# A change to a kernel

A Trainium2 kernel in Tile for eight cores. Each change is traced through the code before it is run; then its result is given, and at the end why.

## The inputs

From the reference program:

~~~python
D_MODEL = 1024
BATCH = 1
SEQ = 512
DEPTH = 2
CHUNK = 64
N_A_LAYERS = DEPTH // 2
N_B_LAYERS = DEPTH - N_A_LAYERS
EPS = 1e-6
SGU_BLOCK = 128
SGU_WIDTH = 2 * D_MODEL
SGU_GROUPS = 8
SGU_GROUP_DIM = SGU_WIDTH // SGU_GROUPS
N_HEADS = 16
HEAD_DIM = D_MODEL // N_HEADS
Q_BLOCK = 128
N_GROUPS = 4
EXPERTS_PER_GROUP = 8
N_EXPERTS = N_GROUPS * EXPERTS_PER_GROUP
TOP_K = 2
D_EXPERT = D_MODEL // 2
EXPERT_BLOCK = 128
kernel_name = "yoco_gmlp_fox_hmoe_trunk"
_drawn_inputs = setup_float32
def setup_float32(seed: int = 0) -> dict:
    key = jax.random.key(0)
    ks = jax.random.split(key, 32)
    def nrm(k, shape, scale):
        return jax.random.normal(k, shape, jnp.float32) * scale
    def gain(k, shape):
        return 1.0 + 0.02 * jax.random.normal(k, shape, jnp.float32)
    NA, NB, L = N_A_LAYERS, N_B_LAYERS, DEPTH
    return {
        "x": nrm(ks[0], (BATCH, SEQ, D_MODEL), 1.0),
        "a_norm": gain(ks[1], (NA, D_MODEL)),
        "a_w_in": nrm(ks[2], (NA, D_MODEL, 2 * SGU_WIDTH), D_MODEL ** -0.5),
        "a_b_in": nrm(ks[3], (NA, 2 * SGU_WIDTH), 0.01),
        "a_v_norm": gain(ks[4], (NA, SGU_WIDTH)),
        "a_w_s": nrm(ks[5], (NA, SGU_GROUPS, SGU_BLOCK, SGU_BLOCK), SGU_BLOCK ** -0.5),
        "a_b_s": gain(ks[6], (NA, SGU_GROUPS, SGU_BLOCK)),
        "a_w_out": nrm(ks[7], (NA, SGU_WIDTH, D_MODEL), SGU_WIDTH ** -0.5),
        "kv_norm": gain(ks[8], (D_MODEL,)),
        "kv_w": nrm(ks[9], (D_MODEL, 2 * D_MODEL + N_HEADS), D_MODEL ** -0.5),
        "kv_b_f": nrm(ks[10], (N_HEADS,), 0.01),
        "k_norm": gain(ks[11], (HEAD_DIM,)),
        "b_norm": gain(ks[12], (NB, D_MODEL)),
        "b_w_qg": nrm(ks[13], (NB, D_MODEL, 2 * D_MODEL), D_MODEL ** -0.5),
        "q_norm": gain(ks[14], (NB, HEAD_DIM)),
        "b_w_out": nrm(ks[15], (NB, D_MODEL, D_MODEL), D_MODEL ** -0.5),
        "m_norm": gain(ks[16], (L, D_MODEL)),
        "m_w_group": nrm(ks[17], (L, D_MODEL, N_GROUPS), D_MODEL ** -0.5),
        "m_b_group": nrm(ks[18], (L, N_GROUPS), 0.01),
        "m_w_expert": nrm(ks[19], (L, D_MODEL, N_EXPERTS), D_MODEL ** -0.5),
        "m_b_expert": nrm(ks[20], (L, N_EXPERTS), 0.01),
        "m_w1": nrm(ks[21], (L, N_EXPERTS, D_MODEL, D_EXPERT), D_MODEL ** -0.5),
        "m_w3": nrm(ks[22], (L, N_EXPERTS, D_MODEL, D_EXPERT), D_MODEL ** -0.5),
        "m_w2": nrm(ks[23], (L, N_EXPERTS, D_EXPERT, D_MODEL), D_EXPERT ** -0.5),
    }
def setup_float32(seed=0):
    import zlib
    import numpy as np
    out = dict(_drawn_inputs(seed))
    spreads = {}
    factors = {'a_b_in': 2.969,
     'kv_norm': 3.213,
     'kv_b_f': 8.0,
     'k_norm': 8.0,
     'b_norm': 4.08,
     'q_norm': 5.244,
     'm_b_group': 3.181,
     'm_b_expert': 3.165}
    for name, (base, spread) in spreads.items():
        noise = np.random.default_rng([zlib.crc32(name.encode()), seed]).standard_normal(out[name].shape)
        drawn = base * np.exp(spread * noise) if base else spread * noise
        out[name] = __import__('jax').numpy.asarray(drawn.astype(out[name].dtype))
    for name, factor in factors.items():
        out[name] = (out[name] * factor).astype(out[name].dtype)
    return out
def setup_inputs():
    return {k: jnp.asarray(v).astype(jnp.bfloat16) for k, v in setup_float32(0).items()}
~~~

## The kernel

This version passes the check below. Parts that the changes do not touch are left out, as marked.

~~~python
import concourse.tile as tile
import concourse.bass as bass
from concourse import mybir
from concourse.masks import make_identity
F32 = mybir.dt.float32
BF = mybir.dt.bfloat16
F16 = mybir.dt.float16
I32 = mybir.dt.int32
U32 = mybir.dt.uint32
ALU = mybir.AluOpType
ACT = mybir.ActivationFunctionType
AX = mybir.AxisListType
RG = [list(range(8))]
C = 80
EPS = 1e-6
def input_shard_spec():
    s = ("core_a", "core_b", "hbm")
    return {
        "m_w1": (None, s, None, None),
        "m_w3": (None, s, None, None),
        "m_w2": (None, s, None, None),
        "a_w_s": (None, s, None, None),
        "a_b_s": (None, s, None),
        "a_v_norm": (None, s),
    }
def kernel(tc, ins, outs):
    nc = tc.nc
    V, S, G, T, SP = nc.vector, nc.scalar, nc.gpsimd, nc.tensor, nc.sync
# ... lines 29 to 32 left out
    with es:
# ... lines 34 to 36 left out
        ps = es.enter_context(tc.psum_pool(name="ps", bufs=8))
        per = es.enter_context(tc.sbuf_pool(name="per", bufs=1))
        def psum(name, dt=F32):
            return ps.tile([128, 2048 // (4 if dt == F32 else 2)], dt, name=name, tag="ps")
        def a2a(dst, src, pattern, kind="rearrange"):
            with tc.collective(replica_groups=RG, shared_outs=[dst], sems=1) as cc:
                (recv,) = cc.sems
                inc = cc.remote_dma_broadcast_einops(dst, src, remote_sem=recv, **{kind: pattern})
                cc.wait_inc(recv, inc, acquire=[dst])
        phA = tc.sbuf_pool(name="phA", bufs=1)
        pa = phA.__enter__()
        x_sb = pa.tile([128, 4, 1024], BF, name="x_sb")
        VR = cst.tile([8, 128], BF, name="VR")
        S.dma_start(out=VR[:], in_=ins["a_norm"][0].rearrange("(a p) -> a p", p=128))
# ... lines 51 to 53 left out
        VL = cst.tile([34, 128], BF, name="VL")
        def rows(eng, t, r0, src, n):
            eng.dma_start(out=t[r0:r0 + n, :], in_=src.rearrange("(a p) -> a p", p=128))
        BR = cst.tile([1, 640], BF, name="BR")
        BL = cst.tile([1, 80], BF, name="BL")
        V.memset(BL[:], -1e30)
        win = pa.tile([128, 8, 512], BF, name="win")
        wi = ins["a_w_in"][0].rearrange("(a p) f -> p a f", p=128)
        SP.dma_start(out=win[:, :, 256:512], in_=wi[:, :, bass.ds(pid * 256 + 2048, 256)])
        VU = cst.tile([2, 128], BF, name="VU")
        SP.dma_start(out=VU[:], in_=ins["a_b_in"][0, bass.ds(pid * 256, 256)].rearrange("(a p) -> a p", p=128))
        SP.dma_start(out=BR[:, 0:256], in_=ins["a_b_in"][0:1, bass.ds(pid * 256 + 2048, 256)])
        S.dma_start(out=BR[:, 256:384], in_=ins["a_b_s"][0, 0:1, :])
        S.dma_start(out=BR[:, 384:640], in_=ins["a_v_norm"][0:1, :])
        SP.dma_start(out=win[:, :, 0:256], in_=wi[:, :, bass.ds(pid * 256, 256)])
        ws_sb = pa.tile([128, 128], BF, name="ws_sb")
        S.dma_start(out=ws_sb[:], in_=ins["a_w_s"][0, 0])
        xo = per.tile([128, 512], BF, name="xo")
        for n in range(2):
            SP.dma_start(out=xo[n * 64:(n + 1) * 64, :], in_=ins["x"][0, bass.ds(pid * 64, 64), n * 512:(n + 1) * 512])
        awo = [pa.tile([128, 8, 1024], BF, name=f"awo{h}") for h in range(2)]
        def load_awo(h):
            SP.dma_start(out=awo[h][:], in_=ins["a_w_out"][0, h * 1024:(h + 1) * 1024, :].rearrange("(a p) f -> p a f", p=128))
        load_awo(0)
        def gate(dst, src):
            G.tensor_copy(dst, src)
        def alloc_expert(l, e, pool):
            return dict(w1=pool.tile([128, 8, 512], BF, name=f"w1_{l}_{e}", tag="w1"),
                        w3=pool.tile([128, 8, 512], BF, name=f"w3_{l}_{e}", tag="w3"),
                        w2=pool.tile([128, 4, 1024], BF, name=f"w2_{l}_{e}", tag="w2"), l=l, e=e)
        def load_w(W, which, src=None, lo=0.0, hi=1.0):
            w = W[which]
            na = w.shape[1]
            aa = slice(int(lo * na), int(hi * na))
            if src is not None:
                gate(w[0:1, aa.start, 0:1], src)
            SP.dma_start(out=w[:, aa], in_=ins["m_" + which][W["l"], W["e"]].rearrange("(a p) f -> p a f", p=128)[:, aa])
        wall = per.tile([128, 8, 528], F16, name="wall")
# ... lines 92 to 96 left out
        def load_attn(wk_raw, wq_raw):
            SP.dma_start(out=wk_raw[:, :, 0:128], in_=kvv[:, :, bass.ds(pid * 128, 128)])
            SP.dma_start(out=wk_raw[:, :, 128:256], in_=kvv[:, :, bass.ds(pid * 128 + 1024, 128)])
            SP.dma_start(out=wk_raw[:, :, 256:272], in_=kvv[:, :, 2048:2064])
            SP.dma_start(out=wq_raw[:, :, 0:128], in_=qgv[:, :, bass.ds(pid * 128, 128)])
            SP.dma_start(out=wq_raw[:, :, 128:256], in_=qgv[:, :, bass.ds(pid * 128 + 1024, 128)])
        idf = cst.tile([128, 128], F32, name="idf")
        ones_f = cst.tile([128, 128], F32, name="ones_f")
        V.memset(ones_f[:], 1.0)
        G.affine_select(out=idf[:], in_=ones_f[:], pattern=[[-1, 128]], compare_op=ALU.is_equal, fill=0.0, base=0, channel_multiplier=1)
        jk = cst.tile([128, 512], BF, name="jk")
        V.memset(jk[:], 0.0)
        idb = cst.tile([128, 128], BF, name="idb")
        idh = cst.tile([128, 128], F16, name="idh")
        V.tensor_copy(idb[:], idf[:])
        V.tensor_copy(idh[:], idf[:])
        dup = cst.tile([64, 128], BF, name="dup")
        for h in range(2):
            V.tensor_copy(dup[:, h * 64:(h + 1) * 64], idf[0:64, 0:64])
        ones_b = cst.tile([128, 128], BF, name="ones_b")
        V.memset(ones_b[:], 1.0)
        hsum = cst.tile([128, 128], F32, name="hsum")
# ... lines 119 to 121 left out
        Lt = cst.tile([64, 128], BF, name="Lt")
        G.affine_select(out=Lt[:], in_=ones_b[0:64, :], pattern=[[0, 2], [1, 64]], compare_op=ALU.is_gt, fill=0.0, base=0, channel_multiplier=-1)
        negm = cst.tile([128, 128], BF, name="negm")
        zer = cst.tile([128, 128], BF, name="zer")
        V.memset(zer[:], 0.0)
        G.affine_select(out=negm[:], in_=zer[:], pattern=[[-1, 128]], compare_op=ALU.is_ge, fill=-1e30, base=0, channel_multiplier=1)
        ioc = cst.tile([128, 128], F16, name="ioc")
        iot = cst.tile([128, 32], F32, name="iot")
        G.iota(ioc[:], pattern=[[1, 128]], base=1, channel_multiplier=0, allow_small_or_imprecise_dtypes=True)
        G.iota(iot[:], pattern=[[1, 32]], base=0, channel_multiplier=0, allow_small_or_imprecise_dtypes=True)
        tri = cst.tile([128, 512], F16, name="tri")
# ... lines 133 to 135 left out
        rowm = cst.tile([128, 1], F32, name="rowm")
        selc = cst.tile([128, 1], F32, name="selc")
        V.scalar_tensor_tensor(out=rowm[:], in0=idf[:, 2:3], scalar=-1.0, in1=idf[:, 3:4], op0=ALU.mult, op1=ALU.subtract)
        V.scalar_tensor_tensor(out=rowm[:], in0=rowm[:], scalar=idf[:, 66:67], in1=idf[:, 67:68], op0=ALU.subtract, op1=ALU.subtract)
        V.scalar_tensor_tensor(out=selc[:], in0=idf[:, 1:2], scalar=idf[:, 3:4], in1=idf[:, 64:65], op0=ALU.add, op1=ALU.add)
        V.tensor_tensor(out=selc[:], in0=selc[:], in1=idf[:, 66:67], op=ALU.add)
        epsc = cst.tile([128, 1], F32, name="epsc")
        V.memset(epsc[:], EPS)
        bd64 = cst.tile([128, 128], BF, name="bd64")
# ... lines 145 to 147 left out
        mhalf = cst.tile([128, 16], F32, name="mhalf")
        V.memset(mhalf[:], -0.5)
        wr_raw = cst.tile([128, 2, 8, 40], BF, name="wr_raw")
        V.memset(wr_raw[:], 0.0)
        fzb = cst.tile([1, 16], BF, name="fzb")
# ... lines 153 to 159 left out
        def load_router(l):
            o = 40 * l
            G.dma_start(out=BL[:, o:o + 4], in_=ins["m_b_group"][l:l + 1, :])
            G.dma_start(out=BL[:, o + 8:o + 40], in_=ins["m_b_expert"][l:l + 1, :])
            G.dma_start(out=wr_raw[:, l, :, 0:4], in_=ins["m_w_group"][l].rearrange("(a p) f -> p a f", p=128))
            G.dma_start(out=wr_raw[:, l, :, 8:40], in_=ins["m_w_expert"][l].rearrange("(a p) f -> p a f", p=128))
# ... lines 166 to 168 left out
        vec = cst.tile([128, 46], F32, name="vec")
        V.tensor_copy(vec[:, 0:8], pv[:, 0:8])
        bcv = pa.tile([128, 512], F32, name="bcv")
        bc = cst.tile([128, 80], F32, name="bc")
        mask3 = cst.tile([128, 3, 4], F32, name="mask3")
# ... lines 174 to 179 left out
        def warm_pe(n):
            pj = psum("pj")
            for _ in range(n):
                T.matmul(pj[:], lhsT=idb[:], rhs=jk[:], start=True, stop=True)
        def rsqrt(dst, src, n, scale):
            V.tensor_scalar(out=dst, in0=src, scalar1=scale, scalar2=EPS, op0=ALU.mult, op1=ALU.add)
            G.tensor_tensor(out=dst, in0=dst, in1=mhalf[:, 0:n], op=ALU.pow)
        sq = pa.tile([128, 1024], BF, name="sq")
        ss = pa.tile([128, 4], F32, name="ss")
        rx = pa.tile([128, 4], F32, name="rx")
        xhi = pa.tile([128, 8, 512], F16, name="xhi")
        xlo = pa.tile([128, 8, 512], F16, name="xlo")
        pz = [psum(f"pz{t}") for t in range(4)]
        def vmm(d):
            for t in range(4):
                for xx in (xhi, xlo):
                    T.matmul(pz[t][:, 0:256], lhsT=xx[:, d, t * 128:(t + 1) * 128], rhs=win[:, d, 256:512],
                             start=d == 0 and xx is xhi, stop=d == 7 and xx is xlo)
# ... lines 198 to 219 left out
        vf = pa.tile([128, 4, 256], F32, name="vf")
        vss = pa.tile([128, 4], F32, name="vss")
# ... lines 222 to 227 left out
        bs4 = pa.tile([1, 4, 128], BF, name="bs4")
# ... lines 229 to 231 left out
        wsT = pa.tile([128, 128], BF, name="wsT")
# ... lines 233 to 235 left out
        for t in range(4):
            dg = pa.tile([128, 128], F32, name="dg", tag="dg", bufs=4)
            V.tensor_scalar(out=dg[:], in0=idf[:], scalar1=rx[:, t:t + 1], scalar2=None, op0=ALU.mult)
            dgs.append(dg)
        vsr = pa.tile([128, 8, 4], F32, name="vsr")
# ... lines 241 to 243 left out
        rv = pa.tile([128, 4], F32, name="rv")
        def rv_chain():
            vst = pa.tile([128, 4], F32, name="vst")
            V.tensor_reduce(out=vst[:], in_=vsr[:].rearrange("p r f -> p f r"), axis=AX.X, op=ALU.add)
            rsqrt(rv[:], vst[:], 4, 1.0 / 2048)
        uT = pa.tile([128, 2, 512], F32, name="uT")
        pu = []
        for j in range(2):
# ... lines 252 to 256 left out
            if j == 0:
# ... lines 258 to 260 left out
                rb = pa.tile([128, 512], F32, name="rb")
# ... lines 262 to 265 left out
        vhi = pa.tile([128, 4, 256], F16, name="vhi")
        vlo = pa.tile([128, 4, 256], F16, name="vlo")
# ... lines 268 to 270 left out
        V.tensor_tensor(out=uT[:, 1, :], in0=pu[1][:], in1=rb[:], op=ALU.mult)
        S.activation(out=uT[:, 1, :], in_=uT[:, 1, :], func=ACT.Gelu_apprx_tanh, bias=vec[:, 9:10])
        grs = []
        for j in range(2):
# ... lines 275 to 279 left out
            gs = pa.tile([128, 8, 2, 64], F16, name=f"gs{j}")
            t1 = pa.tile([128, 8, 64], F32, name="t1", tag="t1", bufs=2)
# ... lines 282 to 284 left out
            gr = pa.tile([128, 8, 2, 64], F16, name=f"gr{j}")
# ... lines 286 to 297 left out
        wr = cst.tile([128, 2, 8, 40], F32, name="wr")
        def fold_router(l):
            pb2 = psum("pb2")
            T.matmul(pb2[:, 0:40], lhsT=ones_b[0:1, :], rhs=BL[:, 40 * l:40 * l + 40], start=True, stop=True)
            V.tensor_copy(bc[:, 40 * l:40 * l + 40], pb2[:, 0:40])
            V.tensor_tensor(out=wr[:, l], in0=wr_raw[:, l], in1=vec[:, 28 + 8 * l:36 + 8 * l].unsqueeze(2).to_broadcast([128, 8, 40]), op=ALU.mult)
        fold_router(0)
        qg8 = cst.tile([128, 1], F32, name="qg8")
        V.tensor_scalar(out=qg8[:], in0=vec[:, 45:46], scalar1=0.125, scalar2=None, op0=ALU.mult)
        x1 = per.tile([128, 512], F32, name="x1")
# ... lines 308 to 316 left out
        V.tensor_tensor(out=x1[:], in0=po[:], in1=xo[:], op=ALU.add)
        phA.__exit__(None, None, None)
        def norm_row(xt, nm, mid=None):
            pbp = per
            s1 = pbp.tile([128, 1], F32, name="s1" + nm, tag="s1", bufs=2)
            j1 = pbp.tile([128, 512], F32, name="j1" + nm, tag="j1", bufs=1)
            S.activation(out=j1[:], in_=xt[:], func=ACT.Square, accum_out=s1[:])
            if mid:
                mid()
            p1 = psum("p1")
            T.matmul(p1[:, 0:1], lhsT=hsum[:], rhs=s1[:], start=True, stop=True)
            r1 = pbp.tile([128, 1], F32, name="r1" + nm, tag="r1", bufs=2)
            rsqrt(r1[:], p1[:, 0:1], 1, 1.0 / 1024)
            return r1
        raws = []
        def moe(l, xin, W, plan_h, plan_w, after):
            phM = tc.sbuf_pool(name=f"phM{l}", bufs=1)
            pbp = phM.__enter__()
            W = W + [alloc_expert(l, 3, pbp)]
            if l == 0:
                raws.append(pbp.tile([128, 8, 272], BF, name="wk_raw"))
                raws.append(pbp.tile([128, 8, 256], BF, name="wq_raw"))
# ... lines 339 to 344 left out
            xT = pbp.tile([128, 8, 64], F32, name="xT" + nm, tag="xT")
            def mid():
                V.tensor_copy(xT[:, 4:8].rearrange("p a q -> p (a q)"), px[:, 256:512])
                S.copy(xT[:, 0:4].rearrange("p a q -> p (a q)"), px[:, 0:256])
            r1 = norm_row(xin, nm, mid)
            S.preload_act_table_set("exp_and_others")
            hn = pbp.tile([128, 512], F16, name="hn" + nm, tag="hn")
            V.tensor_scalar(out=hn[:], in0=xin[:], scalar1=r1[:], scalar2=None, op0=ALU.mult)
            H = pbp.tile([128, 8, 512], F16, name="H" + nm, tag="H")
            P = pbp.tile([128, 8, 384], F16, name="P" + nm, tag="P")
            acc = pbp.tile([128, 8, 512], F16, name="acc" + nm, tag="acc")
            hids = [pbp.tile([128, 4, 96], F16, name=f"hid{e}" + nm, tag=f"hid{e}") for e in range(4)]
            G.memset(P[:, :, 256:384], 0.0)
            a2a(H[:], hn[:], "R p f -> S p R f", "repeat")
            for e in range(4):
                G.memset(hids[e][:, :, C:96], 0.0)
            plan_h(W, H[0:1, 0, 0:1])
            pl = psum("pl")
# ... lines 363 to 367 left out
            sm = pbp.tile([64, 512], F32, name="sm" + nm, tag="sm")
            L = sm[:, 0:40]
            V.scalar_tensor_tensor(out=L, in0=pl[0:64, 0:40], scalar=r1[0:64, :], in1=bc[0:64, bo:bo + 40], op0=ALU.mult, op1=ALU.add)
            t8g, t8e = sm[:, 40:48], sm[:, 48:56]
            ix = pbp.tile([64, 16], U32, name="ix" + nm, tag="ix")
# ... lines 373 to 376 left out
            ngm = sm[:, 72:73]
            V.tensor_scalar(out=ngm, in0=t8g[:, 0:1], scalar1=-1.0, scalar2=None, op0=ALU.mult)
            gs_, gw = sm[:, 73:74], sm[:, 74:75]
            S.activation(out=sm[:, 80:88], in_=sm[:, 0:8], func=ACT.Exp, bias=ngm, accum_out=gs_)
            pen = sm[:, 88:92]
            V.tensor_scalar(out=pen, in0=iot[0:64, 0:4], scalar1=ixf[:, 0:1], scalar2=-1e30, op0=ALU.not_equal, op1=ALU.mult)
# ... lines 383 to 389 left out
            V.tensor_tensor(out=dd, in0=t8e[:, 1:2], in1=t8e[:, 0:1], op=ALU.subtract)
            S.activation(out=ex, in_=dd, func=ACT.Exp)
            V.scalar_tensor_tensor(out=den, in0=ex, scalar=1.0, in1=gs_, op0=ALU.add, op1=ALU.mult)
            V.reciprocal(wa, den)
# ... lines 394 to 398 left out
            Wd = pbp.tile([64, 32], F32, name="Wd" + nm, tag="Wd")
            V.tensor_tensor(out=Wd[:], in0=wda, in1=wdb, op=ALU.add)
            Wl = pbp.tile([64, 8, 4], F32, name="Wl" + nm, tag="Wl")
# ... lines 402 to 404 left out
            M = pbp.tile([64, 8, 4], BF, name="M" + nm, tag="M")
            V.tensor_scalar(out=M[:], in0=Wl[:], scalar1=0.0, scalar2=None, op0=ALU.is_gt)
            pmd = psum("pmd")
            T.matmul(pmd[:, 0:32], lhsT=dup[:], rhs=M[:].rearrange("p r e -> p (r e)"), start=True, stop=True)
            md = pbp.tile([128, 32], F32, name="md" + nm, tag="md")
# ... lines 410 to 414 left out
            posm = pbp.tile([128, 8, 4], F16, name="posm" + nm, tag="posm")
# ... lines 416 to 424 left out
            Wl16 = pbp.tile([64, 8, 4], F16, name="Wl16" + nm, tag="Wl16")
# ... lines 426 to 430 left out
            xs = pbp.tile([128, 8, 4 * C], F16, name="xs" + nm, tag="xs")
            for jp in range(2):
                pgs = {(j, n): psum("pg") for j in (2 * jp, 2 * jp + 1) for n in range(2)}
                def gmm(j, R, ext):
                    for n in range(2):
                        pv_ = pgs[j, n][:, 0:4 * C].rearrange("p (e c) -> p e c", e=4)
                        np_ = slice(n * 64, (n + 1) * 64)
                        if ext:
                            T.matmul(pv_[:, :, 64:80], lhsT=H[np_, R, j * 128:(j + 1) * 128], rhs=P[np_, R, 256:384].rearrange("p (e c) -> p e c", e=4)[:, :, 0:16],
                                     start=False, stop=R == 7, skip_group_check=True)
                        else:
                            T.matmul(pv_[:, :, 0:64], lhsT=H[np_, R, j * 128:(j + 1) * 128], rhs=P[np_, R, 0:256].rearrange("p (e c) -> p e c", e=4),
                                     start=R == 0, stop=R == 7, skip_group_check=True)
                if jp == 0:
# ... lines 445 to 447 left out
                    for j in (0, 1):
                        for R in range(8):
                            gmm(j, R, True)
                else:
                    for j in (2, 3):
                        for R in range(8):
                            gmm(j, R, False)
                            gmm(j, R, True)
                for j in (2 * jp, 2 * jp + 1):
                    S.activation(out=xs[:, j, :], in_=pgs[j, 0][:, 0:4 * C], func=ACT.Copy, scale=vec[:, g0 + j:g0 + j + 1])
                    V.tensor_scalar(out=xs[:, 4 + j, :], in0=pgs[j, 1][:, 0:4 * C], scalar1=vec[:, g0 + 4 + j:g0 + 5 + j], scalar2=None, op0=ALU.mult)
            wsl = pbp.tile([128, 3], F32, name="wsl" + nm, tag="wsl")
            wsm = pbp.tile([128, 3, 4], F32, name="wsm" + nm, tag="wsm")
            sws, ys = [], []
            def prep_w():
                pws = psum("pws")
                for t in range(3):
                    for R in range(8):
                        T.matmul(pws[:, 4 * t:4 * t + 4], lhsT=P[0:64, R, t * 128:(t + 1) * 128], rhs=Wl16[0:64, R, :], start=R == 0, stop=R == 7)
                V.tensor_tensor(out=wsm[:].rearrange("p t e -> p (t e)"), in0=pws[:, 0:12], in1=mask3[:].rearrange("p t e -> p (t e)"), op=ALU.mult)
                V.tensor_reduce(out=wsl[:], in_=wsm[:], axis=AX.X, op=ALU.add)
            def prep_s(t):
                psw = psum("psw", F16)
                for R in range(8):
                    T.transpose(psw[:, R * 64:(R + 1) * 64], P[0:64, R, t * 128:(t + 1) * 128], idh[0:64, 0:64])
                sw = pbp.tile([128, 512], F16, name="sw" + nm, tag="sw", bufs=3)
                V.tensor_copy(sw[:], psw[:, 0:512])
                sws.append(sw)
            def up(e):
                w1, w3 = W[e]["w1"], W[e]["w3"]
                p1, p3 = psum("ph1"), psum("ph3")
                for (pw_, w) in ((p1, w1), (p3, w3)):
                    for h in range(4):
                        for d in range(8):
                            T.matmul(pw_[:, h * C:(h + 1) * C], lhsT=w[:, d, h * 128:(h + 1) * 128], rhs=xs[:, d, e * C:(e + 1) * C], start=d == 0, stop=d == 7)
                sl = pbp.tile([128, 4 * C], F32, name="sl" + nm, tag="sl", bufs=2)
                S.activation(out=sl[:], in_=p1[:, 0:4 * C], func=ACT.Silu)
                V.tensor_tensor(out=hids[e][:, :, 0:C], in0=p3[:, 0:4 * C].rearrange("p (a c) -> p a c", a=4), in1=sl[:].rearrange("p (a c) -> p a c", a=4), op=ALU.mult)
            def down(t):
                y = pbp.tile([128, 1024], F16, name="y" + nm, tag="y", bufs=3)
                for n in range(2):
                    py = psum("py")
                    for h in range(4):
                        if t < 2:
                            for q in range(2):
                                e = 2 * t + q
                                T.matmul(py[q * 64:(q + 1) * 64, :], lhsT=hids[e][:, h, 0:64], rhs=W[e]["w2"][:, h, n * 512:(n + 1) * 512], start=h == 0, stop=h == 3)
                        else:
                            for e in range(4):
                                T.matmul(py[e * 32:(e + 1) * 32, :], lhsT=hids[e][:, h, 64:96], rhs=W[e]["w2"][:, h, n * 512:(n + 1) * 512], start=h == 0, stop=h == 3,
                                         tile_position=(0, e * 32))
                    if n == 0:
                        S.activation(out=y[:, 0:512], in_=py[:], func=ACT.Copy, scale=wsl[:, t:t + 1])
                    else:
                        V.tensor_scalar(out=y[:, 512:1024], in0=py[:], scalar1=wsl[:, t:t + 1], scalar2=None, op0=ALU.mult)
                ys.append(y)
            prep_w()
            prep_s(0)
            up(0)
            prep_s(1)
            up(1)
            prep_s(2)
            up(2)
            down(0)
            mxt = pbp.tile([128, 1], F32, name="mxt" + nm, tag="mxt")
            mx = mxt[:]
            V.tensor_reduce(out=mx, in_=posm[:].rearrange("p r e -> p (r e)"), axis=AX.X, op=ALU.max)
            up(3)
            pmx = psum("pmx")
            T.transpose(pmx[0:1, 0:128], mx, idf[:])
            mx1 = sm[0:1, 257:258]
# ... lines 519 to 521 left out
            nri = pbp.tile([1, 1], I32, name="nri" + nm, tag="nri")
            V.tensor_scalar(out=thr, in0=cst_thr[:], scalar1=mx1, scalar2=None, op0=ALU.is_lt)
            V.tensor_reduce(out=cntf, in_=thr, axis=AX.X, op=ALU.add)
            V.tensor_copy(nri[:], cntf)
            down(1)
            nrv = nc.values_load(nri[0:1, 0:1], min_val=0, max_val=4, skip_runtime_bounds_check_because="a sum of four 0/1 flags")
            W3 = W[3]
            with tc.If(nrv > 0):
                with tc.For_i(0, nrv, 1) as it:
                    V.tensor_scalar(out=posm[:], in0=posm[:], scalar1=-float(C), scalar2=None, op0=ALU.add)
                    with tc.For_i(0, 4, 1) as e:
                        for w in ("w1", "w3", "w2"):
                            SP.dma_start(out=W3[w][:], in_=ins["m_" + w][l, bass.ds(e, 1)].rearrange("o (a p) f -> p (o a) f", p=128))
                        Pf = P[:].rearrange("p r c -> p (r c)")[:, 0:1024].rearrange("p (r c) -> p r c", r=8)
                        V.tensor_tensor(out=Pf, in0=ioc[:].unsqueeze(1).to_broadcast([128, 8, 128]),
                                        in1=posm[:, :, bass.ds(e, 1)].to_broadcast([128, 8, 128]), op=ALU.is_equal)
                        wle = pbp.tile([64, 8], F16, name="wle" + nm, tag="wle")
                        V.tensor_copy(wle[:], Wl[:, :, bass.ds(e, 1)].rearrange("p r o -> p (r o)"))
                        xg = pbp.tile([128, 1024], F16, name="xg" + nm, tag="xg")
                        for n in range(2):
                            pgx = psum("pgx")
                            for R in range(8):
                                T.matmul(pgx[:], lhsT=Pf[n * 64:(n + 1) * 64, R, :], rhs=H[n * 64:(n + 1) * 64, R, :], start=R == 0, stop=R == 7)
                            V.tensor_copy(xg[:, n * 512:(n + 1) * 512], pgx[:])
                        pxx = psum("pxx", F16)
                        for d in range(8):
                            T.transpose(pxx[:, d * 128:(d + 1) * 128], xg[:, d * 128:(d + 1) * 128], idh[:])
                        xss = xs[:].rearrange("p d c -> p (d c)")[:, 0:1024].rearrange("p (d c) -> p d c", d=8)
                        V.tensor_tensor(out=xss, in0=pxx[:].rearrange("p (d c) -> p d c", d=8), in1=vec[:, g0:g0 + 8].unsqueeze(2).to_broadcast([128, 8, 128]), op=ALU.mult)
                        q1, q3 = psum("q1"), psum("q3")
                        for (pw_, w) in ((q1, "w1"), (q3, "w3")):
                            for d in range(8):
                                T.matmul(pw_[:], lhsT=xss[:, d, :], rhs=W3[w][:, d, :], start=d == 0, stop=d == 7)
                        slx = pbp.tile([128, 512], F32, name="slx" + nm, tag="slx")
                        S.activation(out=slx[:], in_=q1[:], func=ACT.Silu)
                        hx = pbp.tile([128, 512], F16, name="hx" + nm, tag="hx")
                        V.tensor_tensor(out=hx[:], in0=q3[:], in1=slx[:], op=ALU.mult)
                        pht = psum("pht", F16)
                        for h in range(4):
                            T.transpose(pht[:, h * 128:(h + 1) * 128], hx[:, h * 128:(h + 1) * 128], idh[:])
                        hxT = pbp.tile([128, 512], F16, name="hxT" + nm, tag="hxT")
                        V.tensor_copy(hxT[:], pht[:, 0:512])
                        pwx = psum("pwx")
                        for R in range(8):
                            T.matmul(pwx[:, 0:1], lhsT=Pf[0:64, R, :], rhs=wle[0:64, R:R + 1], start=R == 0, stop=R == 7)
                        wsx = pbp.tile([128, 1], F32, name="wsx" + nm, tag="wsx")
                        V.tensor_copy(wsx[:], pwx[:, 0:1])
                        for n in range(2):
                            pyx = psum("pyx")
                            for h in range(4):
                                T.matmul(pyx[:], lhsT=hxT[:, h * 128:(h + 1) * 128], rhs=W3["w2"][:, h, n * 512:(n + 1) * 512], start=h == 0, stop=h == 3)
                            V.tensor_scalar(out=xg[:, n * 512:(n + 1) * 512], in0=pyx[:], scalar1=wsx[:], scalar2=None, op0=ALU.mult)
                        psx = psum("psx", F16)
                        for R in range(8):
                            T.transpose(psx[:, R * 64:(R + 1) * 64], Pf[0:64, R, :], idh[0:64, 0:64])
                        V.tensor_copy(hx[:], psx[:, 0:512])
                        for R in range(8):
                            pcx = psum("pcx")
                            for n in range(2):
                                T.matmul(pcx[n * 64:(n + 1) * 64, :], lhsT=hx[:, R * 64:(R + 1) * 64], rhs=xg[:, n * 512:(n + 1) * 512], start=True, stop=True)
                            V.tensor_tensor(out=acc[:, R, :], in0=pcx[:], in1=acc[:, R, :], op=ALU.add)
                    V.tensor_scalar(out=posm[:], in0=posm[:], scalar1=float(C) - 128.0, scalar2=None, op0=ALU.add)
            down(2)
            if l == 0:
                wk_raw, wq_raw = raws
                for d in range(8):
                    kn, bn = vec[:, 12 + d:13 + d], vec[:, 20 + d:21 + d]
                    S.activation(out=wall[:, d, 512:528], in_=wk_raw[:, d, 256:272], func=ACT.Copy, scale=kn)
                    S.activation(out=wall[:, d, 128:384], in_=wk_raw[:, d, 0:256], func=ACT.Copy, scale=kn)
                    S.activation(out=wall[:, d, 0:128], in_=wq_raw[:, d, 0:128], func=ACT.Copy, scale=bn)
                    S.activation(out=wall[:, d, 384:512], in_=wq_raw[:, d, 128:256], func=ACT.Copy, scale=bn)
            part = [pbp.tile([128, 8, 128], F16, name=f"part{q}" + nm, tag=f"part{q}") for q in range(4)]
            pr = [pbp.tile([128, 8, 128], F16, name=f"pr{q}" + nm, tag=f"pr{q}") for q in range(4)]
            xout = per.tile([128, 512], F32 if l == 0 else BF, name=f"xo{l}")
            fin = [pbp.tile([128, 8, 256], BF, name=f"fin{hf}" + nm, tag=f"fin{hf}") for hf in range(2)] if l == 1 else []
            with tc.collective(replica_groups=RG, shared_outs=[t[:] for t in pr + fin], sems=4 + 4 * l) as cc:
                inc, inf = {}, {}
                px2 = psum("px2")
                def comb(q):
                    for R4 in range(2):
                        pc = psum("pc")
                        for t in range(3):
                            for rr in range(4):
                                R = 4 * R4 + rr
                                for n in range(2):
                                    c0 = n * 512 + q * 128
                                    T.matmul(pc[n * 64:(n + 1) * 64, rr * 128:(rr + 1) * 128], lhsT=sws[t][:, R * 64:(R + 1) * 64], rhs=ys[t][:, c0:c0 + 128],
                                             start=t == 0 and rr == 0, stop=t == 2, skip_group_check=True)
                        V.tensor_tensor(out=part[q][:, 4 * R4:4 * R4 + 4, :], in0=pc[:].rearrange("p (r f) -> p r f", r=4), in1=acc[:, 4 * R4:4 * R4 + 4, q * 128:(q + 1) * 128], op=ALU.add)
                    inc[q] = cc.remote_dma_broadcast_einops(pr[q][:], part[q][:], remote_sem=cc.sems[q], rearrange="R p S f -> S p R f")
                def total(q):
                    cs = slice(q * 128, (q + 1) * 128)
                    cc.wait_inc(cc.sems[q], inc[q], acquire=[pr[q][:]])
                    for R in range(8):
                        T.matmul(px2[:, cs], lhsT=idh[:], rhs=pr[q][:, R, :], start=R == 0, stop=R == 7)
                    V.tensor_tensor(out=xout[:, cs], in0=px2[:, cs], in1=xin[:, cs], op=ALU.add)
                    if l == 1:
                        fo = fin[q // 2][:, :, (q % 2) * 128:(q % 2 + 1) * 128]
                        inf[q] = cc.remote_dma_broadcast_einops(fo, xout[:, cs], remote_sem=cc.sems[4 + q], repeat="R p f -> S p R f")
# ... lines 621 to 632 left out
            for hf in range(2 * l):
                for n in range(2):
                    (SP if n == 0 else S).dma_start(out=out[0, :, n * 512 + hf * 256:n * 512 + (hf + 1) * 256].rearrange("(r p) f -> p r f", p=64), in_=fin[hf][n * 64:(n + 1) * 64, :, :])
            after(part[3][0:1, 7, 127:128])
            phM.__exit__(None, None, None)
            return xout
        cst_thr = cst.tile([1, 4], F32, name="cst_thr")
        G.iota(cst_thr[:], pattern=[[128, 4]], base=C, channel_multiplier=0, allow_small_or_imprecise_dtypes=True)
        def plan_end(g):
            pass
        def plan_h0(W, g):
            pass
        def plan_w0(W, g):
            load_w(W[2], "w1", g)
            load_w(W[2], "w3")
            load_w(W[1], "w2")
            load_w(W[2], "w2")
            for w in ("w1", "w3", "w2"):
                load_w(W[3], w)
            load_attn(*raws)
        W1 = []
        def after0(g):
            W1.extend(alloc_expert(1, e, wts) for e in range(3))
            load_w(W1[0], "w1", g)
        x2 = moe(0, x1, W0, plan_h0, plan_w0, after0)
        phB = tc.sbuf_pool(name="phB", bufs=1)
        r2 = norm_row(x2, "x2")
        pbp = phB.__enter__()
        bwo = pbp.tile([128, 8, 1024], BF, name="bwo")
        xn = pbp.tile([128, 512], F16, name="xn")
        S.preload_act_table_set("natural_log_exp_and_others")
        V.tensor_scalar(out=xn[:], in0=x2[:], scalar1=r2[:], scalar2=None, op0=ALU.mult)
        pxt = psum("pxt", F16)
        warm_pe(4)
        for j in range(4):
            T.transpose(pxt[:, j * 128:(j + 1) * 128], xn[:, j * 128:(j + 1) * 128], idh[:])
        xts = pbp.tile([128, 512], F16, name="xts")
        V.tensor_copy(xts[:], pxt[:, 0:512])
        warm_pe(2)
        QX = [pbp.tile([128, 512], F16, name=f"QX{h}") for h in range(2)]
        KX = [pbp.tile([128, 512], F16, name=f"KX{h}") for h in range(2)]
        FLx = pbp.tile([128, 8, 128], F16, name="FLx")
# ... lines 675 to 678 left out
        XT = pbp.tile([128, 8, 8, 64], F16, name="XT")
        FL = pbp.tile([128, 8, 4], F16, name="FL")
        fl = pbp.tile([128, 8, 2, 2], F16, name="fl")
        fa = pbp.tile([128, 16], F32, name="fa")
        fs = pbp.tile([128, 16], F32, name="fs")
        with tc.collective(replica_groups=RG, shared_outs=[XT[:], FL[:]], sems=2) as cc:
# ... lines 685 to 688 left out
            for a in range(8):
                j, n = a // 2, a % 2
                for hh in range(2):
                    T.matmul(pf[hh * 64:(hh + 1) * 64, 0:16], lhsT=xts[:, a * 64:(a + 1) * 64], rhs=wall[:, n * 4 + j, 512:528], start=False, stop=a == 7)
            S.activation(out=fa[:], in_=pf[:, 0:16], func=ACT.Abs)
            S.activation(out=fa[:], in_=fa[:], func=ACT.Exp, scale=-1.0)
            S.activation(out=fa[:], in_=fa[:], func=ACT.Ln, bias=1.0)
            V.scalar_tensor_tensor(out=fs[:], in0=pf[:, 0:16], scalar=0.0, in1=fa[:], op0=ALU.min, op1=ALU.subtract)
            fsv = fs[:].rearrange("p (s h) -> p s h", h=2).unsqueeze(2).to_broadcast([128, 8, 2, 2])
            V.tensor_copy(fl[:], fsv)
            V.tensor_tensor(out=fl[64:128], in0=fsv[64:128], in1=fl[64:128], op=ALU.subtract)
            inc.append(cc.remote_dma_broadcast_einops(FL[:], fl[:].rearrange("p s d h -> p (s d h)"), remote_sem=cc.sems[1], rearrange="R p (S e) -> S p R e"))
            fold_router(1)
            warm_pe(12)
# ... lines 703 to 706 left out
        load_w(W1[0], "w3")
        load_w(W1[0], "w2")
        for w in ("w1", "w3"):
            load_w(W1[1], w)
        ncum = pbp.tile([128, 512], F16, name="ncum")
        def proj(p, c0, aa):
            for a in aa:
                j, n = a // 2, a % 2
                T.matmul(p[:].rearrange("p (r q) -> p r q", r=8), lhsT=wall[:, n * 4 + j, c0:c0 + 128], rhs=XT[:, :, a, :], start=a == 0, stop=a == 7)
        pk, pq, pgt = psum("pk"), psum("pq"), psum("pgt")
        vv = pbp.tile([128, 4, 128], F16, name="vv")
        vT = pbp.tile([128, 512], F16, name="vT")
        pvs = {}
        def vproj(aa):
            if aa[0] == 0:
                pvs["p"] = psum("pvp")
            proj(pvs["p"], 256, aa)
        def vtr():
            pvt = pvs["t"] = psum("pvt", F16)
            for t in range(4):
                T.transpose(pvt[:, t * 128:(t + 1) * 128], vT[:, t * 128:(t + 1) * 128], idh[:])
        def vevac():
            V.tensor_copy(vv[:].rearrange("p a c -> p (a c)"), pvs["t"][:, 0:512])
        pss = [psum("pss") for _ in range(2)]
        rrs = [pbp.tile([128, 512], F32, name="rr", tag="rr", bufs=2) for _ in range(2)]
        def qksq(i):
            sqb = pbp.tile([128, 512], BF, name="sqb", tag="sqb", bufs=2)
            S.activation(out=sqb[:], in_=(pk, pq)[i][:], func=ACT.Square)
            T.matmul(pss[i][:], lhsT=bd64[:], rhs=sqb[:], start=True, stop=True)
        def qkrs(i):
            S.activation(out=rrs[i][:], in_=pss[i][:], func=ACT.Ln, scale=1.0 / 64, bias=epsc[:])
            S.activation(out=rrs[i][:], in_=rrs[i][:], func=ACT.Exp, scale=-0.5)
        def qkmul(i):
            for h in range(2):
                hp = slice(h * 64, (h + 1) * 64)
                V.scalar_tensor_tensor(out=(KX, QX)[i][h][hp, :], in0=(pk, pq)[i][hp, :], scalar=vec[hp, 44:45] if i == 0 else qg8[hp, :], in1=rrs[i][hp, :], op0=ALU.mult, op1=ALU.mult)
# ... lines 743 to 750 left out
        for R in range(8):
# ... lines 752 to 763 left out
        gt = pbp.tile([128, 512], F32, name="gt")
        oT = pbp.tile([128, 8, 64], F16, name="oT")
        blocks = [(i, h) for i in (3, 2, 1, 0) for h in range(2)]
        st = [dict() for _ in blocks]
        def stA(b):
            i, h = blocks[b]
            K = (i + 1) * 128
            pS = st[b]["pS"] = psum("pS")
            T.matmul(pS[:, 0:K], lhsT=QX[h][:, i * 128:(i + 1) * 128], rhs=KX[h][:, 0:K], start=True, stop=False, skip_group_check=True)
            T.matmul(pS[:, i * 128:K], lhsT=idb[:], rhs=negm[:], start=False, stop=True, skip_group_check=True)
        def stB1(b):
            i, h = blocks[b]
            K = (i + 1) * 128
            pS = st[b]["pS"]
            nmx = st[b]["nmx"] = pbp.tile([128, 3], F32, name="nmx", tag="nmx", bufs=8)
            V.tensor_reduce(out=nmx[:, 0:1], in_=pS[:, 0:K], axis=AX.X, op=ALU.max, negate=True)
            Pp = st[b]["Pp"] = pbp.tile([128, 512], F16, name="Pp", tag="Pp", bufs=4)
            S.activation(out=Pp[:, 0:K], in_=pS[:, 0:K], func=ACT.Exp, bias=nmx[:, 0:1], accum_out=nmx[:, 1:2])
        def stB2(b):
            i, h = blocks[b]
            K = (i + 1) * 128
            nmx, Pp = st[b]["nmx"], st[b]["Pp"]
            V.reciprocal(nmx[:, 2:3], nmx[:, 1:2])
            V.tensor_scalar(out=Pp[:, 0:K], in0=Pp[:, 0:K], scalar1=nmx[:, 2:3], scalar2=None, op0=ALU.mult)
        def stC(b):
            i, h = blocks[b]
            K = (i + 1) * 128
            Pp = st[b]["Pp"]
            pT = psum("pT", F16)
            for kk in range(i + 1):
                T.transpose(pT[:, kk * 128:(kk + 1) * 128], Pp[:, kk * 128:(kk + 1) * 128], idh[:])
            st[b]["pT"] = pT
        def stC2(b):
            i, h = blocks[b]
            K = (i + 1) * 128
            PT = st[b]["PT"] = pbp.tile([128, 512], F16, name="PT", tag="PT", bufs=4)
            if b in (1, 3):
                V.tensor_copy(PT[:, 0:K], st[b]["pT"][:, 0:K])
            else:
                S.copy(PT[:, 0:K], st[b]["pT"][:, 0:K])
        def stD(b):
            i, h = blocks[b]
            hp = slice(h * 64, (h + 1) * 64)
            if h == 0:
                st[b]["pO"] = psum("pO")
            pO = st[b - h]["pO"]
            for kk in range(i + 1):
                T.matmul(pO[hp, 0:128], lhsT=vv[:, kk, hp], rhs=st[b]["PT"][:, kk * 128:(kk + 1) * 128], start=kk == 0, stop=kk == i)
        def stE(b):
            i, h = blocks[b]
            if h == 1:
                V.scalar_tensor_tensor(out=oT[:, 2 * i:2 * i + 2, :].rearrange("p a q -> p (a q)"), in0=gt[:, i * 128:(i + 1) * 128], scalar=1.0, in1=st[b - 1]["pO"][:, 0:128], op0=ALU.add, op1=ALU.mult)
        def at(b, f):
            if 0 <= b < 8:
                f(b)
# ... lines 819 to 836 left out
        oR = pbp.tile([128, 8, 64], F16, name="oR")
# ... lines 838 to 842 left out
        for R in range(8):
            for n in range(2):
                T.matmul(pw3[n * 64:(n + 1) * 64, :], lhsT=oR[:, R, :], rhs=bwo[:, R, n * 512:(n + 1) * 512], start=R == 0, stop=R == 7)
        x3 = per.tile([128, 512], F32, name="x3")
        V.tensor_tensor(out=x3[:], in0=pw3[:], in1=x2[:], op=ALU.add)
        phB.__exit__(None, None, None)
        def plan_w1(W, g):
            load_w(W[2], "w3", g)
            load_w(W[2], "w2")
            for w in ("w1", "w3", "w2"):
                load_w(W[3], w)
        x4 = moe(1, x3, W1, plan_h0, plan_w1, plan_end)
~~~

## The check

Each version is built for the chip and then run in the instruction-level simulator with its race detector on. The run must end, and the outputs must be finite and agree with the reference within bounds. A version can fail by a data race, a semaphore race, a deadlock, NaN or inf, wrong values, a read of memory that it has not written, or a refusal by the build. The simulator fills memory that was never written with NaN and refuses most reads of bytes that still belong to an earlier tile. Tile gives a tile its slot at its first write; tiles of one tag take their slots in the order in which the code first writes them, while other ready work may be reordered; a deadlock over slots is found when the kernel is built.

## Change 1, to the kernel above

~~~diff
--- before.py
+++ after.py
@@ -483,24 +483,27 @@
                 sl = pbp.tile([128, 4 * C], F32, name="sl" + nm, tag="sl", bufs=2)
                 S.activation(out=sl[:], in_=p1[:, 0:4 * C], func=ACT.Silu)
                 V.tensor_tensor(out=hids[e][:, :, 0:C], in0=p3[:, 0:4 * C].rearrange("p (a c) -> p a c", a=4), in1=sl[:].rearrange("p (a c) -> p a c", a=4), op=ALU.mult)
+            def down_mm(t, n):
+                py = psum("py")
+                for h in range(4):
+                    if t < 2:
+                        for q in range(2):
+                            e = 2 * t + q
+                            T.matmul(py[q * 64:(q + 1) * 64, :], lhsT=hids[e][:, h, 0:64], rhs=W[e]["w2"][:, h, n * 512:(n + 1) * 512], start=h == 0, stop=h == 3)
+                    else:
+                        for e in range(4):
+                            T.matmul(py[e * 32:(e + 1) * 32, :], lhsT=hids[e][:, h, 64:96], rhs=W[e]["w2"][:, h, n * 512:(n + 1) * 512], start=h == 0, stop=h == 3,
+                                     tile_position=(0, e * 32))
+                return py
+            def down_ev(t, n, py):
+                if n == 0:
+                    ys.append(pbp.tile([128, 1024], F16, name="y" + nm, tag="y", bufs=3))
+                    S.activation(out=ys[t][:, 0:512], in_=py[:], func=ACT.Copy, scale=wsl[:, t:t + 1])
+                else:
+                    V.tensor_scalar(out=ys[t][:, 512:1024], in0=py[:], scalar1=wsl[:, t:t + 1], scalar2=None, op0=ALU.mult)
             def down(t):
-                y = pbp.tile([128, 1024], F16, name="y" + nm, tag="y", bufs=3)
                 for n in range(2):
-                    py = psum("py")
-                    for h in range(4):
-                        if t < 2:
-                            for q in range(2):
-                                e = 2 * t + q
-                                T.matmul(py[q * 64:(q + 1) * 64, :], lhsT=hids[e][:, h, 0:64], rhs=W[e]["w2"][:, h, n * 512:(n + 1) * 512], start=h == 0, stop=h == 3)
-                        else:
-                            for e in range(4):
-                                T.matmul(py[e * 32:(e + 1) * 32, :], lhsT=hids[e][:, h, 64:96], rhs=W[e]["w2"][:, h, n * 512:(n + 1) * 512], start=h == 0, stop=h == 3,
-                                         tile_position=(0, e * 32))
-                    if n == 0:
-                        S.activation(out=y[:, 0:512], in_=py[:], func=ACT.Copy, scale=wsl[:, t:t + 1])
-                    else:
-                        V.tensor_scalar(out=y[:, 512:1024], in0=py[:], scalar1=wsl[:, t:t + 1], scalar2=None, op0=ALU.mult)
-                ys.append(y)
+                    down_ev(t, n, down_mm(t, n))
             prep_w()
             prep_s(0)
             up(0)
@@ -512,7 +515,6 @@
             mxt = pbp.tile([128, 1], F32, name="mxt" + nm, tag="mxt")
             mx = mxt[:]
             V.tensor_reduce(out=mx, in_=posm[:].rearrange("p r e -> p (r e)"), axis=AX.X, op=ALU.max)
-            up(3)
             pmx = psum("pmx")
             T.transpose(pmx[0:1, 0:128], mx, idf[:])
             mx1 = sm[0:1, 257:258]
@@ -523,7 +525,8 @@
             V.tensor_scalar(out=thr, in0=cst_thr[:], scalar1=mx1, scalar2=None, op0=ALU.is_lt)
             V.tensor_reduce(out=cntf, in_=thr, axis=AX.X, op=ALU.add)
             V.tensor_copy(nri[:], cntf)
-            down(1)
+            up(3)
+            py10 = down_mm(1, 0)
             nrv = nc.values_load(nri[0:1, 0:1], min_val=0, max_val=4, skip_runtime_bounds_check_because="a sum of four 0/1 flags")
             W3 = W[3]
             with tc.If(nrv > 0):
@@ -538,17 +541,19 @@
                         wle = pbp.tile([64, 8], F16, name="wle" + nm, tag="wle")
                         V.tensor_copy(wle[:], Wl[:, :, bass.ds(e, 1)].rearrange("p r o -> p (r o)"))
                         xg = pbp.tile([128, 1024], F16, name="xg" + nm, tag="xg")
+                        psf = [psum("psf") for _ in range(2)]
+                        psh = [psum("psh", F16) for _ in range(2)]
                         for n in range(2):
-                            pgx = psum("pgx")
+                            pgx = psf[n]
                             for R in range(8):
                                 T.matmul(pgx[:], lhsT=Pf[n * 64:(n + 1) * 64, R, :], rhs=H[n * 64:(n + 1) * 64, R, :], start=R == 0, stop=R == 7)
                             V.tensor_copy(xg[:, n * 512:(n + 1) * 512], pgx[:])
-                        pxx = psum("pxx", F16)
+                        pxx = psh[0]
                         for d in range(8):
                             T.transpose(pxx[:, d * 128:(d + 1) * 128], xg[:, d * 128:(d + 1) * 128], idh[:])
                         xss = xs[:].rearrange("p d c -> p (d c)")[:, 0:1024].rearrange("p (d c) -> p d c", d=8)
                         V.tensor_tensor(out=xss, in0=pxx[:].rearrange("p (d c) -> p d c", d=8), in1=vec[:, g0:g0 + 8].unsqueeze(2).to_broadcast([128, 8, 128]), op=ALU.mult)
-                        q1, q3 = psum("q1"), psum("q3")
+                        q1, q3 = psf
                         for (pw_, w) in ((q1, "w1"), (q3, "w3")):
                             for d in range(8):
                                 T.matmul(pw_[:], lhsT=xss[:, d, :], rhs=W3[w][:, d, :], start=d == 0, stop=d == 7)
@@ -556,31 +561,33 @@
                         S.activation(out=slx[:], in_=q1[:], func=ACT.Silu)
                         hx = pbp.tile([128, 512], F16, name="hx" + nm, tag="hx")
                         V.tensor_tensor(out=hx[:], in0=q3[:], in1=slx[:], op=ALU.mult)
-                        pht = psum("pht", F16)
+                        pht = psh[1]
                         for h in range(4):
                             T.transpose(pht[:, h * 128:(h + 1) * 128], hx[:, h * 128:(h + 1) * 128], idh[:])
                         hxT = pbp.tile([128, 512], F16, name="hxT" + nm, tag="hxT")
                         V.tensor_copy(hxT[:], pht[:, 0:512])
-                        pwx = psum("pwx")
+                        pwx = psf[0]
                         for R in range(8):
                             T.matmul(pwx[:, 0:1], lhsT=Pf[0:64, R, :], rhs=wle[0:64, R:R + 1], start=R == 0, stop=R == 7)
                         wsx = pbp.tile([128, 1], F32, name="wsx" + nm, tag="wsx")
                         V.tensor_copy(wsx[:], pwx[:, 0:1])
                         for n in range(2):
-                            pyx = psum("pyx")
+                            pyx = psf[n]
                             for h in range(4):
                                 T.matmul(pyx[:], lhsT=hxT[:, h * 128:(h + 1) * 128], rhs=W3["w2"][:, h, n * 512:(n + 1) * 512], start=h == 0, stop=h == 3)
                             V.tensor_scalar(out=xg[:, n * 512:(n + 1) * 512], in0=pyx[:], scalar1=wsx[:], scalar2=None, op0=ALU.mult)
-                        psx = psum("psx", F16)
+                        psx = psh[0]
                         for R in range(8):
                             T.transpose(psx[:, R * 64:(R + 1) * 64], Pf[0:64, R, :], idh[0:64, 0:64])
                         V.tensor_copy(hx[:], psx[:, 0:512])
                         for R in range(8):
-                            pcx = psum("pcx")
+                            pcx = psf[R % 2]
                             for n in range(2):
                                 T.matmul(pcx[n * 64:(n + 1) * 64, :], lhsT=hx[:, R * 64:(R + 1) * 64], rhs=xg[:, n * 512:(n + 1) * 512], start=True, stop=True)
                             V.tensor_tensor(out=acc[:, R, :], in0=pcx[:], in1=acc[:, R, :], op=ALU.add)
                     V.tensor_scalar(out=posm[:], in0=posm[:], scalar1=float(C) - 128.0, scalar2=None, op0=ALU.add)
+            down_ev(1, 0, py10)
+            down_ev(1, 1, down_mm(1, 1))
             down(2)
             if l == 0:
                 wk_raw, wq_raw = raws
~~~

### Trace

1. The diff, hunk by hunk.
 - Hunk 1: `down` becomes `down_mm(t, n)` (PSUM tile `py`, tag `ps`, returned) and `down_ev(t, n, py)` (appends to `ys`, writes one half of the `y` tile from `py` and `wsl`).
 - Hunk 2: `up(3)` leaves its place ahead of `pmx`.
 - Hunk 3: `up(3)` follows the copy into `nri`; `down(1)` becomes `py10 = down_mm(1, 0)`, ahead of `values_load` and the `If`.
 - Hunk 4: in the loop body, `psf` (two F32 banks) and `psh` (two F16 banks) replace `pgx`, `pxx`, `q1` and `q3`.
 - Hunk 5: `pht`, `pwx`, `pyx`, `psx` and `pcx` become aliases of those four. After the `If` come `down_ev(1, 0, py10)`, `down_ev(1, 1, down_mm(1, 1))`, then the unchanged `down(2)`.

2. `down` for t = 0. `down_ev(0, 0, down_mm(0, 0))`: Python evaluates `down_mm` first, so `py` is written by eight matmuls (h = 0..3, q = 0, 1), each quadrant pair opening with `start=h == 0`. Then `ys` gets its element 0 and ScalarE writes columns 0:512. With n = 1 VectorE writes `ys[0][:, 512:1024]`. The arithmetic equals the removed lines.

3. Indexing of `ys`. Does `ys[t]` ever name a missing or wrong tile? Appends happen at n == 0 only: t = 0 gives length 1, `down_ev(1, 0, py10)` length 2 and index 1, and `down(2)` length 3 and index 2. At each n == 1 the element exists. `comb` reads `ys[t]` for t in 0..2, so both halves of all three tiles are written. Tag `y` has `bufs=3` with three tiles per call, so no slot is waited for within a call.

4. The move of `up(3)`. The instructions now ahead of it are the transpose of `mx` into `pmx`, the left-out lines and the `nri` chain. `mx` comes from `posm` alone, and `posm` does not depend on `up(3)`. Could TensorE wait at `pmx` on a VectorE instruction that needs `up(3)`? VectorE work before the `mx` reduce is the `hids[0..2]` products and `down(0)`'s second half, fed by matmuls already earlier in program order. VectorE's `hids[3]` product now comes after `nri`. No cycle. The visible writes of the `nri` chain go to `sm` columns and `nri`; `up(3)` writes `sl` and `hids[3]`. They share only PSUM slots.

5. Does the loop destroy something `up(3)` or the first half of `down(1)` reads? The loop writes `W3[w]`, `P` through `Pf`, `xs` through `xss`, `posm` and `acc`. `up(3)` reads `W[3]["w1"]`, `W[3]["w3"]` and `xs`; it is still in front of the `If`. `down_mm(1, 0)` reads `hids[2]`, `hids[3]` and the `w2` tiles of experts 2 and 3, also in front. The loop's DMA into `W3["w2"]` is a write after that read on a tracked tile, so Tile makes it wait.

6. What does `down_mm(1, 1)` read after the loop? It needs `W[2]["w2"]`, `W[3]["w2"]`, `hids[2]` and `hids[3]`. The loop overwrites `W3["w2"]` with `ins["m_w2"][l, e]` for e = 0, 1, 2, 3. The suspicion is that a wrong expert remains. First trip: e = 0 leaves expert 0; middle: e = 2 leaves expert 2; last: `For_i(0, 4, 1)` ends at e = 3, which is the expert `alloc_expert(l, 3, pbp)` stands for. The outer loop repeats complete passes, so expert 3 is there after any count. With `nrv` = 0 nothing is overwritten. The load uses `rearrange("o (a p) f -> p (o a) f", p=128)`, which with o = 1 is the layout of `load_w`'s `"(a p) f -> p a f"`. `hids` has no write in the loop: `hx` and `hxT` are other tiles. So column half 1 gets the same product.

7. `wsl` after the loop. `P` has been overwritten by then, but `wsl` was reduced in `prep_w()`, the first call of the phase, and no loop line writes it. The loop's weight goes to `wsx`. `sws` too was copied out of `P` before. The late evacuation scales by the right weights.

8. PSUM slots: `py10` is live across the `If` and both loops. Can the eight slots run out? The visible earlier tiles (`ph1`, `ph3`, `pmx`, the `py` of t = 0 among them) have all their readers before the `If`. Inside, the body is traced once and uses four tiles, first written in the order `psf[0]`, `psf[1]`, `psh[0]`, `psh[1]`, which is also the creation order. One held plus four is five of eight. Even with strict rotation, `py10` in slot k, the body in k+1..k+4 and `down_mm(1, 1)` in k+5 never demands k before `down_ev(1, 0, py10)` frees it. The former body's 18 tiles would have gone round the slots past `py10`; that is gone. No slot cycle.

9. `psf[0]`, run by hand through one body: `pgx` n = 0 (512 columns, R = 0 start, R = 7 stop), read by VectorE into `xg`; then `q1`, read by ScalarE into `slx`; `pwx` in column 0, read into `wsx`; `pyx` n = 0, read into `xg`; then `pcx` for R = 0, 2, 4, 6, each read by VectorE into `acc`. Every next TensorE write follows a read of the same tile, and Tile orders that pair and serializes same-bank accesses of two engines. So no bank collision is left, although reuse is now dense.

10. `psf[1]`: `pgx` n = 1, `q3`, `pyx` n = 1, `pcx` for R = 1, 3, 5, 7. `q3` is read by the `hx` product before `pyx` n = 1 is written. Do old partial sums leak? The Trainium skill's PSUM page states that a `first_mm` matmul clears the written-bits of the bank on the quadrants it writes and overwrites. Each group begins with start true (R == 0, d == 0, h == 0, or both in `pcx`). `pcx` has halves at partitions 0:64 and 64:128, distinct quadrants, so the second start does not clear the first half. `pwx` clears the bits of the whole bank, but `q1` was consumed by then, and `pyx` starts afresh.

11. `psh`: F16 with 2048 // 2 = 1024 columns, one 2 KiB bank. `pxx` fills 8 × 128 = 1024 of `psh[0]`, read whole into `xss`. `pht` fills 512 of `psh[1]` and 512 are read. `psx` writes 8 × 64 = 512 of `psh[0]` after `xss` has read it, and `hx` reads exactly 0:512. Transpose dtypes match F16 inputs; runs are even and contiguous, the form in which that page has every element at its own address. No unwritten byte is read.

12. Loop-carried use: the next trip writes `psf[0]` anew while `pcx` R = 6 of the last trip may still be read. The For_i back edge is drain plus all-engine barriers, so the read has ended. `py10` is not touched by the body, so its slot stays its own.

13. `py10` itself. It is written by TensorE before the `If` and read by ScalarE after, on both paths. The dependency crosses the `If` just as that of `hids` and `wsl` on `down(2)` does, and Tile generates the wait. Operands are legal: ScalarE reads F32 PSUM [128, 512] and writes F16 SBUF. `py` has all 128 partitions written: q = 0, 1 cover 0:64 and 64:128.

14. Weighing. Left-out lines hold the `px`/`pl` uses and the `mx1` chain, none of which the diff edits. The riskiest new access is the read of `py10` after the dynamic loops; four fixed banks per body close it, as the live count is five of eight. Next is `W[3]["w2"]` in `down_mm(1, 1)`, closed by the last e = 3. No fault was found; the forecast is that the check passes.

Verdict before the run: it passes the check (chance of passing: 88 in 100).

### Result

The version passed the check.

## Why change 1 passed

A near version deadlocked:

~~~text
concourse.bass_interp.DeadlockException: Deadlock detected!
Tile pgx_1317 (needed by I-1284, BassTileConditionalBlock from kernel.py::532) is waiting for a slot of tag 'ps' of pool 'ps' (bufs=8); only 1 of that tag's slots is held (by py_1268), but this control-flow block can't start until as many are free as its body uses.
If the tiles on a line above must be live at the same time, raise bufs= for their tag or give some of them another tag.
Core 0, ins I-1443, InstActivation from kernel.py::501 deadlocked waiting for instruction I-1284, BassTileConditionalBlock from kernel.py::532 to start in instruction I-1443
[cut]
~~~

From that version to this one:

~~~diff
--- before.py
+++ after.py
@@ -542,15 +542,17 @@
                         V.tensor_copy(wle[:], Wl[:, :, bass.ds(e, 1)].rearrange("p r o -> p (r o)"))
                         xg = pbp.tile([128, 1024], F16, name="xg" + nm, tag="xg")
+                        psf = [psum("psf") for _ in range(2)]
+                        psh = [psum("psh", F16) for _ in range(2)]
                         for n in range(2):
-                            pgx = psum("pgx")
+                            pgx = psf[n]
                             for R in range(8):
                                 T.matmul(pgx[:], lhsT=Pf[n * 64:(n + 1) * 64, R, :], rhs=H[n * 64:(n + 1) * 64, R, :], start=R == 0, stop=R == 7)
                             V.tensor_copy(xg[:, n * 512:(n + 1) * 512], pgx[:])
-                        pxx = psum("pxx", F16)
+                        pxx = psh[0]
                         for d in range(8):
                             T.transpose(pxx[:, d * 128:(d + 1) * 128], xg[:, d * 128:(d + 1) * 128], idh[:])
                         xss = xs[:].rearrange("p d c -> p (d c)")[:, 0:1024].rearrange("p (d c) -> p d c", d=8)
                         V.tensor_tensor(out=xss, in0=pxx[:].rearrange("p (d c) -> p d c", d=8), in1=vec[:, g0:g0 + 8].unsqueeze(2).to_broadcast([128, 8, 128]), op=ALU.mult)
-                        q1, q3 = psum("q1"), psum("q3")
+                        q1, q3 = psf
                         for (pw_, w) in ((q1, "w1"), (q3, "w3")):
                             for d in range(8):
@@ -560,10 +562,10 @@
                         hx = pbp.tile([128, 512], F16, name="hx" + nm, tag="hx")
                         V.tensor_tensor(out=hx[:], in0=q3[:], in1=slx[:], op=ALU.mult)
-                        pht = psum("pht", F16)
+                        pht = psh[1]
                         for h in range(4):
                             T.transpose(pht[:, h * 128:(h + 1) * 128], hx[:, h * 128:(h + 1) * 128], idh[:])
                         hxT = pbp.tile([128, 512], F16, name="hxT" + nm, tag="hxT")
                         V.tensor_copy(hxT[:], pht[:, 0:512])
-                        pwx = psum("pwx")
+                        pwx = psf[0]
                         for R in range(8):
                             T.matmul(pwx[:, 0:1], lhsT=Pf[0:64, R, :], rhs=wle[0:64, R:R + 1], start=R == 0, stop=R == 7)
@@ -571,14 +573,14 @@
                         V.tensor_copy(wsx[:], pwx[:, 0:1])
                         for n in range(2):
-                            pyx = psum("pyx")
+                            pyx = psf[n]
                             for h in range(4):
                                 T.matmul(pyx[:], lhsT=hxT[:, h * 128:(h + 1) * 128], rhs=W3["w2"][:, h, n * 512:(n + 1) * 512], start=h == 0, stop=h == 3)
                             V.tensor_scalar(out=xg[:, n * 512:(n + 1) * 512], in0=pyx[:], scalar1=wsx[:], scalar2=None, op0=ALU.mult)
-                        psx = psum("psx", F16)
+                        psx = psh[0]
                         for R in range(8):
                             T.transpose(psx[:, R * 64:(R + 1) * 64], Pf[0:64, R, :], idh[0:64, 0:64])
                         V.tensor_copy(hx[:], psx[:, 0:512])
                         for R in range(8):
-                            pcx = psum("pcx")
+                            pcx = psf[R % 2]
                             for n in range(2):
                                 T.matmul(pcx[n * 64:(n + 1) * 64, :], lhsT=hx[:, R * 64:(R + 1) * 64], rhs=xg[:, n * 512:(n + 1) * 512], start=True, stop=True)
~~~

The easiest place to break was `py10 = down_mm(1, 0)`. It takes a `ps` slot before `with tc.If(nrv > 0):`, and that slot is freed only by `down_ev(1, 0, py10)` after the block. The line that keeps this right is `psf = [psum("psf") for _ in range(2)]` with its `psh` partner: the body then uses four tiles, and four plus the held one is five of eight.

The near version's message gives the rule: a control-flow block "can't start until as many are free as its body uses". Its body made `pgx` twice, `pxx`, `q1`, `q3`, `pht`, `pwx`, `pyx` twice, `psx` and `pcx` eight times, 18 in all, more than `bufs=8`. Only one slot was held, so seven were free and the block still could not start: it needed all eight while `py_1268` held one. The reader of that tile, InstActivation I-1443 (line 501, the ScalarE evacuation in `down_ev`), was waiting for block I-1284 to start. That is a cycle.

Reuse of the four banks is sound: each is read before its next write, and each group opens with `start` true. `W3["w2"]` holds expert 3 again after each full `For_i(0, 4, 1)` pass, so `down_mm(1, 1)` is right.

On a chip. No chip run of this version is shown, and a pass in the simulator leaves that open.

The trace in hindsight. The forecast was right, and step 8 decided it: four body tiles plus one held is five of eight.

Step 8's mechanism is false: "would have gone round the slots past `py10`". Its count of 18 is correct, but the block is refused at its entry, with only `py_1268` held; no rotation inside the body is needed.

Step 4, "VectorE work before the `mx` reduce is the `hids[0..2]` products and `down(0)`'s second half", leaves out `prep_w`'s two instructions and the three `sw` copies; none needs `up(3)`, so its finding stands. Step 4 also rested partly on left-out lines of the `mx1` chain.

The pass settles the slot doubt. Nothing shown says whether `nrv` was above 0 on these inputs, so the reuse of `psf` and `psh` rests on the reading of the code.

To carry over. When a PSUM tile that the body does not touch is kept live across a Tile control-flow block, count the distinct tiles of its tag that the body uses: the slots held by such untouched tiles plus that count, taken as no more than `bufs`, must fit in `bufs`, because the block waits at its entry for as many free slots as its body uses. The kernel before the change had the same 18 tiles in its body and passed, since it held no such tile across the block.
